# A change to a kernel

A Trainium2 kernel in raw Bass. Each change is traced through the code before it is run; then its result is given, and at the end why.

## The inputs

From the reference program:

~~~python
D_MODEL = 2048
BATCH = 1
SEQ = 512
DEPTH = 2
DEC_BATCH = 8
DEC_SEQ = 4
PAST_LEN = 2048
PAGE_SIZE = 128
WINDOW = 128
ATT_HEAD_DIM = 64
ATT_Q_HEADS = D_MODEL // ATT_HEAD_DIM
ATT_KV_HEADS = 8
ATT_GROUP = ATT_Q_HEADS // ATT_KV_HEADS
ATT_INNER = ATT_Q_HEADS * ATT_HEAD_DIM
ATT_KV_WIDTH = ATT_KV_HEADS * ATT_HEAD_DIM
ATT_BLOCK = WINDOW
ATT_IN_COLS = ATT_INNER + 2 * ATT_KV_WIDTH + ATT_INNER
M_HEADS = 8
M_DV = D_MODEL // M_HEADS
M_DK = M_DV // 2
M_QK_WIDTH = M_HEADS * M_DK
M_INNER = M_HEADS * M_DV
M_CHUNK = 64
M_IN_COLS = 2 * M_QK_WIDTH + 3 * M_INNER + 2 * M_HEADS
N_ATT_LAYERS = (DEPTH + 1) // 2
N_MLSTM_LAYERS = DEPTH // 2
NORM_EPS = 1e-6
kernel_name = "hybrid_swa_sink_mlstm_sandwich_adaln_step"
_drawn_inputs = setup_inputs
def setup_inputs(seed: int = 0) -> dict:
    key = jax.random.key(seed)
    ks = jax.random.split(key, 24)
    f32 = jnp.float32
    w_buf = min(WINDOW, PAST_LEN)
    nrm = lambda k, shape, s=1.0: (jax.random.normal(k, shape, f32) * s).astype(f32)
    b_if_i = nrm(ks[18], (N_MLSTM_LAYERS, M_HEADS), 0.1)
    b_if_f = jnp.broadcast_to(jnp.linspace(3.0, 6.0, M_HEADS, dtype=f32), (N_MLSTM_LAYERS, M_HEADS)) \
        + nrm(ks[19], (N_MLSTM_LAYERS, M_HEADS), 0.1)
    return {
        "x_prompt": nrm(ks[0], (BATCH, SEQ, D_MODEL)),
        "x_sample": nrm(ks[1], (DEC_BATCH, DEC_SEQ, D_MODEL)),
        "c_prompt": nrm(ks[2], (BATCH, D_MODEL)),
        "c_sample": nrm(ks[3], (DEC_BATCH, D_MODEL)),
        "cache_k": nrm(ks[4], (N_ATT_LAYERS, DEC_BATCH, w_buf, ATT_KV_HEADS, ATT_HEAD_DIM)),
        "cache_v": nrm(ks[5], (N_ATT_LAYERS, DEC_BATCH, w_buf, ATT_KV_HEADS, ATT_HEAD_DIM)),
        "state_C": nrm(ks[6], (N_MLSTM_LAYERS, DEC_BATCH, M_HEADS, M_DK, M_DV)),
        "state_n": nrm(ks[7], (N_MLSTM_LAYERS, DEC_BATCH, M_HEADS, M_DK)),
        "state_m": nrm(ks[8], (N_MLSTM_LAYERS, DEC_BATCH, M_HEADS)),
        "w_ada": nrm(ks[9], (DEPTH, D_MODEL, 3 * D_MODEL), 0.5 * D_MODEL ** -0.5),
        "b_ada": nrm(ks[10], (DEPTH, 3 * D_MODEL), 0.02),
        "g_pre": 1.0 + nrm(ks[11], (DEPTH, D_MODEL), 0.02),
        "g_post": 1.0 + nrm(ks[12], (DEPTH, D_MODEL), 0.02),
        "w_in_attn": nrm(ks[13], (N_ATT_LAYERS, D_MODEL, ATT_IN_COLS), D_MODEL ** -0.5),
        "sinks": nrm(ks[14], (N_ATT_LAYERS, ATT_Q_HEADS), 0.5),
        "w_out_attn": nrm(ks[15], (N_ATT_LAYERS, ATT_INNER, D_MODEL), ATT_INNER ** -0.5),
        "w_in_mlstm": nrm(ks[16], (N_MLSTM_LAYERS, D_MODEL, M_IN_COLS), D_MODEL ** -0.5),
        "b_if_mlstm": jnp.concatenate([b_if_i, b_if_f], axis=-1),
        "g_head_mlstm": 1.0 + nrm(ks[20], (N_MLSTM_LAYERS, M_HEADS, M_DV), 0.02),
        "w_out_mlstm": nrm(ks[17], (N_MLSTM_LAYERS, M_INNER, D_MODEL), M_INNER ** -0.5),
    }
def setup_inputs(seed=0):
    import zlib
    import numpy as np
    out = dict(_drawn_inputs(seed))
    spreads = {}
    factors = {'g_post': 5.008, 'g_head_mlstm': 8.0}
    for name, (base, spread) in spreads.items():
        noise = np.random.default_rng([zlib.crc32(name.encode()), seed]).standard_normal(out[name].shape)
        drawn = base * np.exp(spread * noise) if base else spread * noise
        out[name] = __import__('jax').numpy.asarray(drawn.astype(out[name].dtype))
    for name, factor in factors.items():
        out[name] = (out[name] * factor).astype(out[name].dtype)
    return out
~~~

## The kernel

This version passes the check below. Parts that the changes do not touch are left out, as marked.

~~~python
from contextlib import ExitStack
import numpy as np
import concourse.bass as bass
from concourse import mybir
F32 = mybir.dt.float32
F32R = mybir.dt.float32r
ALU = mybir.AluOpType
ACT = mybir.ActivationFunctionType
AX = mybir.AxisListType.X
ds = bass.ds
P = 128
D = 2048
KT = D // P
TP = 512
NB, ND = 8, 4
TS = NB * ND
T = TP + TS
# ... lines 18 to 20 left out
QH, KVH, HD = 32, 8, 64
GR = 4
MH, DK, DV = 8, 128, 256
# ... lines 24 to 43 left out
SQ_PARTS = {(5, 1): range(0, 4), (5, 3): range(4, 8), (6, 1): range(8, 12), (6, 3): range(12, KT)}
STRIPS = 4
RING = 4
PIECES = [(kg, t) for kg in range(4) for t in range(5)]
# ... lines 48 to 58 stand in the diff
    c[:, C_ONE:C_ONE + P] = 1.0
    slopes = (2.0 ** (-8.0 * np.arange(1, QH + 1) / QH)).astype(np.float32)
    c[:, C_SLP:C_SLP + QH] = slopes
    p = np.arange(P)
# ... lines 63 to 76 left out
    j = np.arange(NB * WIN)[None, :]
    dc = t + WIN - j % WIN
    c[:, C_NEGS:C_NEGS + 1024] = np.where((j // WIN == b) & (dc < WIN), -dc, BIG)
    j = np.arange(TS)[None, :]
    dn = t - j % ND
    c[:, C_NEGS + 1024:C_NEGS + 1056] = np.where((j // ND == b) & (dn >= 0), -dn, BIG)
    s, t = np.arange(P)[:, None], np.arange(P)[None, :]
# ... lines 84 to 90 stand in the diff
    out = {}
    for name, size in sizes:
        out[name] = (at, size)
        at += size
    assert at <= ARENA, at
    return out
UW = offsets([(f"strip{i}", SW) for i in range(RING)])
XW = offsets([("x", KT * T), ("sq", 2 * T), ("r", T), ("vec", P)])
# ... lines 99 to 108 stand in the diff
    n = base + c * per + k
    return n if r is None else r * per + n
def fixed(eng, value):
# ... lines 112 to 114 left out
        self.eng, self.sem, self.base, self.k, self.it, self.per = eng, sem, 0, 0, (None, 0), 0
# ... lines 116 to 120 left out
        self.base, self.k, self.it, self.per = self.base + self.k, 0, (reg, 0), per
    def leave(self, iters):
        assert self.k == self.per, f"a loop body has {self.k} steps, not {self.per}"
        self.base, self.k, self.it, self.per = self.base + iters * self.per, 0, (None, 0), 0
def trunk(nc, x_prompt, x_sample, c_prompt, c_sample, cache_k, cache_v, state_C, state_n, state_m,
# ... lines 126 to 128 left out
    with ExitStack() as ctx:
        def sb(name, shape, dt=F32):
            return ctx.enter_context(nc.sbuf_tensor(name, shape, dt))
        def sem(name):
            return ctx.enter_context(nc.semaphore(name))
# ... lines 134 to 143 left out
        fix = sb("fix", [P, C_FIX])
# ... lines 145 to 149 left out
        MX = ctx.enter_context(nc.psum_tensor("MX", [P, 4, 512], F32))
        def area(table, name):
            a, n = table[name]
            return arena[:, a:a + n]
        ident = fix[:, C_ID:C_ID + P]
        ones = fix[:, C_ONE:C_ONE + P]
# ... lines 156 to 166 left out
        vT, vtok = area(A0, "vT"), area(A0, "vtok")
# ... lines 168 to 175 left out
        PT = soft[:, 1024:1536]
        negd, negs = area(A0, "negd"), area(A0, "negs")
        q1, k1, v1 = area(A1, "q"), area(A1, "k"), area(A1, "v").rearrange("p (a t) -> p a t", a=2)
# ... lines 179 to 193 stand in the diff
        qa, qn, emt = area(A1, "qa"), area(A1, "qn"), area(A1, "emt")
        hh = area(A1, "h").rearrange("p (a t) -> p a t", a=2)
        aB = area(A1, "h")[:, 0:TP]
        cs = area(A1, "cs").rearrange("p (b e) -> p b e", b=NB)
        sB = area(A1, "sb").rearrange("p (j t) -> p j t", j=3)
# ... lines 199 to 204 stand in the diff
        LI = area(A1, "h")[GP, 0:T]
        LF = area(A1, "h")[GP, T:2 * T]
        Ub = area(A1, "qa")[GP, :]
        Wr = area(A1, "qn")[GP, :]
        Bc = area(A1, "emt")[GP, :]
        Mr = area(A1, "S")[GP, 0:T]
        tg = area(A1, "D")[GP, 0:16]
        m0s = area(A1, "D")[GP, 16:24]
# ... lines 213 to 261 left out
        gl_in, gate_done = sem("gl_in"), sem("gate_done")
        gate_d, gate_a = sem("gate_d"), sem("gate_a")
        gate_ps, gate_v, gate_cols = sem("gate_ps"), sem("gate_v"), sem("gate_cols")
        tr1_ready, vt_done, wk_done, rb_done = sem("tr1_ready"), sem("vt_done"), sem("wk_done"), sem("rb_done")
        sc1_ready, arg_done, ab_done, emt_done = (sem("sc1_ready"), sem("arg_done"), sem("ab_done"),
                                                  sem("emt_done"))
        Dexp_done, P_done = sem("Dexp_done"), sem("P_done")
        G_ready, sb_done, S_done = sem("G_ready"), sem("sb_done"), sem("S_done")
        dsarg_done, dsexp_done, Ps_done = sem("dsarg_done"), sem("dsexp_done"), sem("Ps_done")
# ... lines 271 to 276 stand in the diff
        cs_in, cs_out, Sp_out = sem("cs_in"), sem("cs_out"), sem("Sp_out")
        nT_ps, nT_done = sem("nT_ps"), sem("nT_done")
        fin_ready, fin_a = sem("fin_ready"), sem("fin_a")
# ... lines 280 to 332 left out
        def _(sp):
# ... lines 334 to 412 left out
            for n, (kg, t) in enumerate(PIECES):
                sp.wait_ge(fin_a, n + 1)
                rows_, cols = (P if t < 4 else TS), slice(512 * kg, 512 * kg + 512)
                dst = y_prompt[0, P * t:P * t + P, cols] if t < 4 else y_sample.rearrange("b t d -> (b t) d")[:, cols]
# ... lines 417 to 421 left out
        def _(pool):
# ... lines 423 to 428 left out
            for t in range(5):
# ... lines 430 to 438 left out
                if t == 1:
                    pool.dma_start(nsink[:, 0:QH], sinks.broadcast_to([P, QH])).then_inc(sink_in, 16)
                    for a in range(2):
                        for bl in range(2):
                            src = sinks.rearrange("o (m a l h) -> (o a l) m h", m=GR, a=2, l=2)[2 * a + bl]
                            p0 = 64 * a + 32 * bl
                            for h in range(2):
                                dst = nsink[p0:p0 + 32, QH + 4 * h:QH + 4 * h + 4]
# ... lines 447 to 455 left out
            pool.dma_start(area(A0, "negd"), const[:, C_NEGD:C_NEGD + 768]).then_inc(mask_in, 16)
            pool.dma_start(area(A0, "negs"), const[:, C_NEGS:C_NEGS + 1056]).then_inc(mask_in, 16)
# ... lines 458 to 462 left out
            def store_kv(it):
# ... lines 464 to 469 left out
                pool.dma_start(nv_p.rearrange(flat)[0][:, ds(m * P, P)], vtok[:, 384:512]).then_inc(kv_stored, 16)
# ... lines 471 to 475 left out
            pool.dma_start(nk_s[0, :, 0:WIN - ND], cache_k[0, :, ND:WIN]).then_inc(kv_stored, 16)
            pool.dma_start(nv_s[0, :, 0:WIN - ND], cache_v[0, :, ND:WIN]).then_inc(kv_stored, 16)
# ... lines 478 to 495 left out
            pool.wait_ge(x_ready, KT)
            pool.dma_start(x_spill, xflat).then_inc(spilled, 16)
            pool.wait_ge(spilled, 32)
# ... lines 499 to 505 stand in the diff
            C_in = state_C[0].rearrange("b h k e -> h k b e")
# ... lines 507 to 514 stand in the diff
                h = c if r is None else r + c
                pool.wait_ge(gate_done, 1)
                pool.wait_ge(S_done, val(0, 1, it, 1))
                pool.dma_start(nC_p.rearrange("o b h k e -> (o b h) k e")[ds(h, 1)].rearrange("o k e -> (o k) e"),
                               S[:, 3, :]).then_inc(Sp_out, 16)
                new, at = fixed(pool, val(0, NB, it, NB)), fixed(pool, h)
                pool.wait_ge(gate_done, 1)
                pool.wait_ge(cnew_done, new)
                pool.dma_start(C_out[ds(at, 1)].rearrange("o k b e -> (o k) b e"), cs).then_inc(cs_out, 16)
                if more:
                    pool.wait_ge(gate_done, 1)
                    pool.wait_ge(cs_out, val(0, 16, it, 16))
                    pool.dma_start(cs, C_in[ds(h + 1, 1)].rearrange("o k b e -> (o k) b e")).then_inc(cs_in, 16)
# ... lines 528 to 535 left out
            pool.wait_ge(cs_out, 16 * MH)
            pool.wait_ge(Sp_out, 16 + 16 * MH)
            pool.wait_ge(head_done, 1 + MH)
# ... lines 539 to 545 left out
        def _(pe):
            mm, tr = pe.matmul, pe.transpose
# ... lines 548 to 590 left out
            tr(MX[:, 2, 0:80], gvec, ident[0:80, 0:80]).then_inc(vec_ps, 1)
# ... lines 592 to 628 left out
            def kv_turn(m):
# ... lines 630 to 636 left out
                tr(MX[0:TS, 1, 2 * P:3 * P], kT[:, P + TP:P + T], ident).then_inc(tv_ready, 1)
# ... lines 638 to 656 left out
            def sample_turn(m, half):
# ... lines 658 to 660 left out
                tr(MX[0:TS, 2, 0:P], SPs[:, 1024:1056], ident).then_inc(ts_ready, 1)
# ... lines 662 to 758 left out
            def out_product(ph, h_base, n, extra={}):
# ... lines 760 to 777 left out
                for f in range(2):
                    last = mm(MX[:, f, 0:HT], ones, rB[:, HT * f:HT * f + HT], start=True, stop=True)
# ... lines 780 to 782 left out
            entry("gate", it0, 0, {}, 2 * KT)
            def gate_turn():
                pe.wait_ge(gate_d, 1)
# ... lines 786 to 792 stand in the diff
                if p == 0:
                    pe.wait_ge(gate_cols, 1)
                    pe.wait_ge(*freed_at("l1", m, L1K.rindex("V")))
                    pe.wait_ge(head_done, val(1, 1, m))
                    for bank, src in ((0, k1), (1, v1[:, 0, :]), (2, v1[:, 1, :])):
# ... lines 798 to 814 stand in the diff
                    pe.wait_ge(arg_done, val(0, 1, m, 1))
                    pe.wait_ge(ab_done, val(0, 1, m, 1))
                    pe.wait_ge(emt_done, val(0, 2, m, 1))
                    for c in range(4):
                        mm(MX[:, 1 + c // 2, DV * (c % 2):DV * (c % 2) + DV], wk[:, c, :], vt1[:, c, :],
                           start=True, stop=True)
# ... lines 821 to 828 stand in the diff
                    for blk in range(2):
                        for c in range(4):
                            o = MX[:, blk, P * c:P * c + P]
                            mm(o, vt1[:, c, P * blk:P * blk + P], Dm[:, P * c:P * c + P],
                               start=True, stop=(c == 0))
                            if c:
                                mm(o, S[:, c - 1, P * blk:P * blk + P], qa[:, P * c:P * c + P],
                                   start=False, stop=True)
                    mm(MX[:, 2, :], ones, Dm[:, :], start=True, stop=False)
                    mm(MX[:, 2, P:TP], ones, qn[:, P:TP], start=False, stop=True).then_inc(num_ready, 1)
# ... lines 839 to 859 stand in the diff
                    pe.wait_ge(hsq_done, val(0, 2, m, 2))
                    mm(MX[:, 0, 0:NB], ks, wbh, start=True, stop=True)
                    for f in range(2):
                        for blk in range(2):
                            last = mm(MX[:, 1 + f, 0:HT], ones, hsq[:, blk, HT * f:HT * f + HT],
                                      start=(blk == 0), stop=(blk == 1))
# ... lines 866 to 881 left out
            def normaliser_turn():
                pe.wait_ge(head_done, 1 + MH)
                tr(MX[0:72, 0, 0:P], nout, ident).then_inc(nT_ps, 1)
# ... lines 885 to 895 left out
        def _(act):
# ... lines 897 to 901 left out
            act.dma_start(fix[:, :], const[:, 0:C_FIX]).then_inc(const_in, 16)
# ... lines 903 to 910 left out
            fn(cT[:, 0:KT * NSEQ], MX[:, 3, 0:KT * NSEQ], ACT.Copy).then_inc(ct_ready, 1)
            def round_hi(ph, it, e, j=0):
# ... lines 913 to 916 left out
                if ph == "gate":
                    fn(w_hi[s][:, :].rearrange("p (k a n) -> p k a n", k=KT, n=32)[:, :, 0:2, 0:8],
                       raw[s][:, 0:KT * 16].rearrange("p (k a n) -> p k a n", k=KT, n=8),
                       ACT.Copy).then_inc(hi_done, 1)
                    return
                fn(w_hi[s][:, :], raw[s][:, :], ACT.Copy).then_inc(hi_done, 1)
            def mod_copy(n):
# ... lines 924 to 926 left out
                fn(misc[0:MROWS, 0:512], PJ[0:MROWS, 2 * pair_of("ada0", n), :], ACT.Copy).then_inc(mod_copied, 1)
# ... lines 928 to 938 left out
            def modulate(l, n):
                act.wait_ge(hs_done, l + 1)
                fn(h_hi[:, :, TP:T], obuf[:, :, TP:T], ACT.Copy).then_inc(hs_hi, 1)
# ... lines 942 to 949 left out
            def split_out(blocks):
                for k in blocks:
                    fn(h_hi[:, k, :], obuf[:, k, :], ACT.Copy).then_inc(hh_hi, 1)
            for e in range(8):
# ... lines 954 to 963 left out
                if e < 5:
# ... lines 965 to 967 left out
                    for b in range(2):
                        fn(xw[:, 4 * b:4 * b + 4, P * e:P * e + n],
                           MX[:, b, 0:4 * n].rearrange("p (k t) -> p k t", k=4), ACT.Copy).then_inc(xe_a, 1)
# ... lines 971 to 974 left out
            def attend(m, p):
                if p == 0:
                    act.wait_ge(tv_ready, val(0, 1, m, 1))
                    act.wait_ge(kv_stored, val(32, 64, m))
                    fn(vtok, MX[:, 0, :], ACT.Copy).then_inc(tv_done, 1)
                    fn(kout, MX[:, 1, 0:P], ACT.Copy).then_inc(tv_done, 1)
                    fn(vks[0:TS, 0:P], MX[0:TS, 1, P:2 * P], ACT.Copy).then_inc(tv_done, 1)
                    fn(vks[0:TS, P:2 * P], MX[0:TS, 1, 2 * P:3 * P], ACT.Copy).then_inc(tv_done, 1)
                if p in (2, 5):
                    half = p // 3
                    act.wait_ge(smax_ready, val(0, 2, m, half + 1))
                    fn(SPs, SPs, ACT.Exp, bias=st[:, 1:2], accum_out=st[:, 2:3]).then_inc(sexp_ready, 1)
                    fn(st[:, 4:5], st[:, 3:4], ACT.Exp).then_inc(sexp_ready, 1)
                if p in (4, 8):
                    half = p // 8
                    act.wait_ge(ts_ready, val(0, 2, m, half + 1))
                    fn(PTs, MX[:, 0:2, :].rearrange("p a t -> p (a t)"), ACT.Copy).then_inc(pts_done, 1)
                    fn(PTn, MX[0:TS, 2, 0:P], ACT.Copy).then_inc(pts_done, 1)
                if 0 <= p - 12 < 16:
                    x = p - 12
                    act.wait_ge(tr_ready, val(0, 16, m, x + 1))
                    fn(PT, MX[:, 2, :], ACT.Copy).then_inc(pt_done, 1)
                if 0 <= p - 10 < 16:
# ... lines 998 to 1004 left out
                    fn(st[:, o + 8:o + 10], st[:, o + 4:o + 6], ACT.Exp).then_inc(pexp_ready, 1)
            def empty0(it, m, e, nq, nz):
# ... lines 1007 to 1022 left out
                if kind == "K":
# ... lines 1024 to 1027 left out
                    fn(two(kS[64:128, P:]), pj(pair, slice(0, 64)), ACT.Copy).then_inc(freed["a"], 1)
                if kind == "V":
                    fn(two(vT), pj(pair), ACT.Copy).then_inc(freed["a"], 1)
# ... lines 1031 to 1058 left out
            def out_product(ph, clear=()):
                def empty(k, used, blk):
# ... lines 1061 to 1065 left out
                    fn(obuf[:, ds(blk, 1), :].rearrange("p o (a t) -> p (o a) t", a=2), pj(pair),
                       ACT.Copy).then_inc(freed["a"], 1)
                def ahead(k, r):
# ... lines 1069 to 1071 left out
                    fn(w_hi[s][:, :], raw[s][:, :], ACT.Copy).then_inc(hi_done, 1)
                for seg in SEGS[ph]:
                    for r, i, k in blocks_of(act, ph, seg):
# ... lines 1075 to 1078 left out
                        else:
# ... lines 1080 to 1083 left out
                            fn(misc[0:MROWS, 0:512], MX[0:MROWS, 2, :], ACT.Copy).then_inc(mod_copied, 1)
# ... lines 1085 to 1099 left out
            fn(two(LI), pj(pair_of("gate", 0), slice(0, 8)), ACT.Copy).then_inc(gate_a, 1)
            fn(two(LF), pj(pair_of("gate", 0), slice(32, 40)), ACT.Copy).then_inc(freed["a"], 1)
            def gates():
                act.wait_ge(gate_v, 1)
                chain(fn(Bc, Bc, ACT.Exp, scale=-1.0))
# ... lines 1105 to 1111 stand in the diff
                h = c if r is None else r + c
                if p == 0:
                    act.wait_ge(tr1_ready, val(0, 1, m, 1))
# ... lines 1115 to 1121 stand in the diff
                    fn(emt[:, 0:TP], MX[:, 3, :], ACT.Exp, scale=-1.0).then_inc(emt_done, 1)
                    act.wait_ge(arg_done, val(0, 1, m, 1))
                    for ch in range(4):
                        dc = Dm[:, P * ch:P * ch + P]
                        fn(dc, dc, ACT.Exp, bias=Uc[:, ds(h + 8 * ch, 1)]).then_inc(Dexp_done, 1)
                if p == 2:
                    act.wait_ge(G_ready, val(0, 1, m, 1))
                    fn(sB, MX[:, 3, P:P + 3 * TS].rearrange("p (j t) -> p j t", j=3), ACT.Copy).then_inc(sb_done, 1)
                    act.wait_ge(dsarg_done, val(0, 1, m, 1))
                    fn(Ds[0:TS, :], Ds[0:TS, :], ACT.Exp, bias=Uc[0:TS, ds(h + 32, 1)]).then_inc(dsexp_done, 1)
                    fn(emt[:, TP:T], sB[:, 2, :], ACT.Exp, scale=-1.0).then_inc(emt_done, 1)
                if p == 4:
# ... lines 1134 to 1139 stand in the diff
                    for blk in range(2):
                        fn(hsq[:, blk, :], hh[:, blk, :], ACT.Square).then_inc(hsq_done, 1)
                if p == 8:
                    act.wait_ge(ms1_done, val(0, 1, m, 1))
                    fn(qa, qa, ACT.Sqrt).then_inc(rt1_done, 1)
            def empty1(it, m, e, seen):
# ... lines 1146 to 1154 left out
                if kind in "QKV":
# ... lines 1156 to 1160 left out
                    dst = {"Q": q1, "K": k1, "V": v1[:, seen, :]}[kind]
# ... lines 1162 to 1183 left out
            act.wait_ge(head_done, MH)
# ... lines 1185 to 1187 left out
            act.wait_ge(head_done, 1 + MH)
# ... lines 1189 to 1199 left out
        def _(dve):
            chain = Chain(dve, dch)
            tt, ts, stt, cp = dve.tensor_tensor, dve.tensor_scalar, dve.scalar_tensor_tensor, dve.tensor_copy
# ... lines 1203 to 1210 left out
            ts(c_rows, c_rows, 0.5, None, ALU.mult).then_inc(ct_rows, 1)
            dve.wait_ge(vec_ps, 1)
            cp(gT[:, :], MX[:, 2, 0:80]).then_inc(g_ready, 1)
            dve.wait_ge(g_ready, 1)
            chain(ts(gT[:, 64:80], gT[:, 64:80], 0.25, None, ALU.mult))
            def split_lo(ph, it, e, j=0):
                s = slot_of(ph, e, j)
                dve.wait_ge(hi_done, unit_no(ph, it, e, j) + 1)
                if ph == "gate":
                    view = "p (k a n) -> p k a n"
                    tt(w_lo[s][:, :].rearrange(view, k=KT, n=32)[:, :, 0:2, 0:8],
                       raw[s][:, 0:KT * 16].rearrange(view, k=KT, n=8),
                       w_hi[s][:, :].bitcast(F32).rearrange(view, k=KT, n=32)[:, :, 0:2, 0:8],
                       ALU.subtract).then_inc(lo_done, 1)
# ... lines 1225 to 1231 left out
            def mean_square(n):
# ... lines 1233 to 1236 left out
                ts(two(rB), MX[:, 0:2, 0:HT], 1.0 / D, EPS, ALU.mult, ALU.add).then_inc(ms_ready, 1)
# ... lines 1238 to 1240 left out
            def gain(l):
                A = modT[:, 48 * l + 16:48 * l + 32, :]
                gp = gT[:, KT * l:KT * l + KT].unsqueeze(2).broadcast_to([P, KT, NSEQ])
                stt(A, A, 1.0, gp, ALU.add, ALU.mult).then_inc(A_ready, 1)
# ... lines 1245 to 1249 left out
            def norm_split(l, n):
# ... lines 1251 to 1259 left out
                tt(x4, x4, per_seq(modT[:, 48 * l:48 * l + 16, 1:NSEQ]), ALU.add).then_inc(hs_done, 1)
# ... lines 1261 to 1274 left out
                tt(h_lo[:, :, TP:T], xs, h_hi[:, :, TP:T].bitcast(F32), ALU.subtract).then_inc(hs_ready, 1)
# ... lines 1276 to 1364 left out
            def attend(m, p):
                if p == 0:
                    dve.wait_ge(ck_ready, val(0, 1, m, 1))
                    for j in range(2):
# ... lines 1369 to 1371 left out
                        cp(ckS[64:128, cols], MX[0:64, 2 + j, :]).then_inc(ck_done, 1)
# ... lines 1373 to 1387 left out
            def empty_z(ph, it, e, blk, nth):
                dve.wait_ge(th_done, nth)
                ob = obuf[:, ds(blk, 1), :].rearrange("p o (a t) -> p (o a) t", a=2)
                stt(ob, ob, 1.0, pj(pair_of(ph, e)), ALU.add, ALU.mult).then_inc(freed["d"], 1)
# ... lines 1392 to 1421 left out
            def out_product(ph, clear=()):
                base = KT if ph == "out0" else 3 * KT
                def ahead(k, r):
                    s = slot_of(ph, k + 1)
                    dve.wait_ge(hi_done, r * 2 + (UNIT0[ph] + k + 2))
                    tt(w_lo[s][:, :], raw[s][:, :], w_hi[s][:, :].bitcast(F32), ALU.subtract).then_inc(lo_done, 1)
                def add(k, r):
# ... lines 1429 to 1431 left out
                    tt(rB, rB, sqb[:, k % 2, :], ALU.add).then_inc(sq_used, 1)
# ... lines 1433 to 1454 left out
            def residual(l, n):
# ... lines 1456 to 1469 left out
                def added(k):
                    dve.wait_ge(y_scaled, k + (KT * l + 1))
                    xk = xw[:, ds(k, 1), 0:TP].rearrange("p o t -> p (o t)")
                    tt(xk, xk, obuf[:, ds(k, 1), 0:TP].rearrange("p o t -> p (o t)"), ALU.add).then_inc(x_ready, 1)
# ... lines 1474 to 1486 left out
            def gates():
                dve.wait_ge(gate_a, 1)
                dve.wait_ge(freed["a"], FREED0["a"]["gate"] + 1)
                dve.wait_ge(gl_in, 96)
# ... lines 1491 to 1493 left out
                tt(Bc, Bc, LF, ALU.max).then_inc(gate_v, 1)
                dve.wait_ge(gate_a, 2)
# ... lines 1496 to 1498 left out
                for ch in range(4):
                    cc = slice(P * ch, P * ch + P)
                    chain(dve.tensor_tensor_scan(Bc[:, cc], orow, LF[:, cc], 0.0, ALU.mult, ALU.add))
                B4 = Bc[:, TP:T].rearrange("p (b t) -> p b t", t=ND)
                F4 = LF[:, TP:T].rearrange("p (b t) -> p b t", t=ND)
                chain(cp(B4[:, :, 0], F4[:, :, 0]))
                for t in range(1, ND):
                    chain(tt(B4[:, :, t], B4[:, :, t - 1], F4[:, :, t], ALU.add))
                chain(tt(Ub, LI, Bc, ALU.subtract))
# ... lines 1508 to 1559 stand in the diff
                       cm.unsqueeze(1).broadcast_to([P, 4, P]), ALU.add).then_inc(arg_done, 1)
                    dve.wait_ge(ab_done, val(0, 1, m, 1))
                    chain(tt(qa[:, 0:TP], q1[:, 0:TP], aB, ALU.mult))
                    dve.wait_ge(Dexp_done, val(0, 4, m, 4))
                    tt(Dm, Dm, MX[:, 0, :], ALU.mult).then_inc(P_done, 1)
                if p == 2:
                    dve.wait_ge(G_ready, val(0, 1, m, 1))
                    dve.wait_ge(sb_done, val(0, 1, m, 1))
                    dve.wait_ge(Sp_out, val(16, 16, m))
# ... lines 1569 to 1576 left out
                    cp(nout[:, ds(h + 64, 1)], nn[:, 3:4]).then_inc(S_done, 1)
                    tt(Ds[0:TS, :], sB[0:TS, 0, :], sm[0:TS, :], ALU.add).then_inc(dsarg_done, 1)
                    chain(tt(qa[:, TP:T], q1[:, TP:T], sB[:, 1, :], ALU.mult))
                    chain(tt(qn[:, TP:T].rearrange("p (b t) -> p b t", t=ND), qa[:, TP:T].rearrange("p (b t) -> p b t", t=ND),
                             nsT[:, :, ds(h, 1)].broadcast_to([P, NB, ND]), ALU.mult))
                    dve.wait_ge(dsexp_done, val(0, 1, m, 1))
                    tt(Ds[0:TS, :], Ds[0:TS, :], MX[0:TS, 3, 64:64 + TS], ALU.mult).then_inc(Ps_done, 1)
                if p == 4:
                    dve.wait_ge(abs_done, val(0, 1, m, 1))
# ... lines 1586 to 1593 stand in the diff
                    chain(dve.reciprocal(qs_, qs_))
                    tt(hh[:, :, TP:T], MX[:, 3, 0:64].rearrange("p (a t) -> p a t", a=2),
                       qs_.unsqueeze(1).broadcast_to([P, 2, TS]), ALU.mult).then_inc(hout_done, 1)
                if p == 7:
# ... lines 1598 to 1604 stand in the diff
                    no = nout[:, 0:64].rearrange("p (b h) -> p b h", b=NB)[:, :, ds(h, 1)].rearrange("p b o -> p (b o)")
                    al = sB[:, 1, :].rearrange("p (b t) -> p b t", t=ND)[:, :, 3]
                    ns = nsT[:, :, ds(h, 1)].rearrange("p b o -> p (b o)")
                    chain(tt(no, ns, al, ALU.mult))
                    chain(tt(no, no, MX[:, 0, 0:NB], ALU.add))
# ... lines 1610 to 1618 left out
            def empty1(it, e, seen):
# ... lines 1620 to 1625 left out
                if kind == "O":
# ... lines 1627 to 1629 left out
                    stt(ob, misc[:, :], 1.0, ob, ALU.add, ALU.mult).then_inc(freed["d"], 1)
            def layer1(it, prev):
                seen = dict.fromkeys("ZOQKV", 0)
                for e in range(len(L1K) + 1):
# ... lines 1634 to 1643 left out
                        gate_maxima()
                    for at, i in ((e - 1, 1), (e, 0)):
                        if 0 <= at < len(L1K):
# ... lines 1647 to 1653 stand in the diff
                layer1((r, 1), (r, 0))
            chain.leave(MH - 1)
            split_out(3, range(7))
            memory((None, MH - 1), 8)
            dve.wait_ge(head_done, 1 + MH)
            split_out(3, range(7, KT))
            dve.wait_ge(nT_ps, 1)
            cp(area(A1, "wk")[0:72, 0:P], MX[0:72, 0, 0:P]).then_inc(nT_done, 1)
# ... lines 1662 to 1684 left out
~~~

## The check

Each version is built for the chip and then run in the instruction-level simulator with its race detector on. The run must end, and the outputs must be finite and agree with the reference within bounds. A version can fail by a data race, a semaphore race, a deadlock, NaN or inf, wrong values, a read of memory that it has not written, or a refusal by the build. The simulator fills memory that was never written with NaN and refuses most reads of bytes that still belong to an earlier tile.

## Change 1, to the kernel above

~~~diff
--- before.py
+++ after.py
@@ -48,11 +48,12 @@
 SW = 4 * 512
 MROWS = 105
 C_ID, C_ONE, C_SLP, C_SLS, C_SEL = 0, 128, 256, 288, 296
-C_FIX = 305
-C_NEGD, C_NEGS = 305, 305 + 768
+C_OH, C_O3, C_SS = 305, 313, 337
+C_FIX = C_SS + 2 * TS
+C_NEGD, C_NEGS = C_FIX, C_FIX + 768
 C_L0 = C_NEGS + 1056
 C_CM, C_SM, C_BM = C_L0, C_L0 + 128, C_L0 + 160
-C_ALL = C_L0 + 168
+C_ALL = C_L0 + 170
 def constants():
     c = np.zeros((P, C_ALL), np.float32)
     c[:, C_ID:C_ID + P] = np.eye(P)
@@ -84,7 +85,17 @@
     c[:, C_CM:C_CM + P] = np.where(s <= t, 0.0, BIG)
     s, t = np.arange(TS)[:, None], np.arange(TS)[None, :]
     c[0:TS, C_SM:C_SM + TS] = np.where((s // ND == t // ND) & (s <= t), 0.0, BIG)
-    c[0:TS, C_BM:C_BM + NB] = (np.arange(TS)[:, None] // ND == np.arange(NB)[None, :])
+    for j in range(4):
+        for s in range(TS):
+            b = s // ND
+            if b % 4 == j:
+                c[32 * j + s, C_BM + b] = 1.0
+                c[32 * j + s, C_BM + NB + b // 4] = 1.0
+                c[32 * j + s, C_SS + TS * (b // 4) + s] = 1.0
+    for j in range(3):
+        for h in range(MH):
+            c[32 * j + h, C_OH + h] = 1.0
+            c[32 * j + h, C_O3 + MH * j + h] = 1.0
     return c
 ARENA = 12520
 def offsets(sizes, at=0):
@@ -99,10 +110,10 @@
 A0 = offsets([("q", 4 * TP), ("qs", P), ("kT", P + T), ("kS", P + T), ("vT", T), ("vtok", TP),
               ("vks", 256), ("kout", P), ("ckraw", 1024), ("cv", 1024), ("ckT", 1024), ("ckS", 1024),
               ("soft", 1536), ("negd", 768), ("negs", 1056)])
-A1 = offsets([("q", T), ("k", T), ("v", 2 * T), ("vtok", 4 * DV), ("wk", 4 * P), ("rows", 3 * T),
+A1 = offsets([("q", T), ("k", T), ("v", 2 * T), ("vtok", 4 * DV), ("wk", 4 * P), ("R", T), ("RB", TP), ("RS", 3 * TS), ("ksv", 3 * P), ("wks", 2 * P), ("wbh", 8), ("wbq", 16),
               ("S", 4 * DV), ("n", 8), ("D", TP), ("qa", T), ("qn", T), ("emt", T), ("h", 2 * T),
               ("cs", NB * DV), ("sb", 3 * TS), ("Ds", TS), ("Uc", 40), ("wc", 40), ("wb", 64),
-              ("nsT", 64), ("nout", 72), ("cm", 128), ("sm", 32), ("bm", 8)])
+              ("nsT", 64), ("nout", 72), ("cm", 128), ("sm", 32), ("bm", 10)])
 SLOW = dict(allow_slow_non_contiguous=True)
 def val(base, per, it, k=0):
     r, c = it
@@ -179,15 +190,15 @@
         hsq = v1
         vt1 = area(A1, "vtok").rearrange("p (c e) -> p c e", c=4)
         wk = area(A1, "wk").rearrange("p (c e) -> p c e", c=4)
-        rows = area(A1, "rows")
-        wks = rows[0:TS, 0:1024].rearrange("p (b e) -> p b e", b=NB)
-        ksv = rows[0:TS, 1024:1408]
+        wks = area(A1, "wks").rearrange("p (c e) -> p c e", c=2)
+        ksv, wbh = area(A1, "ksv"), area(A1, "wbh")
         ks, vs = ksv[:, 0:P], ksv[:, P:3 * P]
-        wbh = rows[0:TS, 1408:1416]
         GP = slice(64, 64 + MH)
-        BP = slice(96, 96 + MH)
-        R = rows[GP, :].rearrange("p (j t) -> p j t", j=3)
-        RB = rows[BP, :].rearrange("p (j t) -> p j t", j=3)
+        Rt, RBt = area(A1, "R"), area(A1, "RB")
+        R = [Rt[32 * j:32 * j + MH, :] for j in range(3)]
+        RB = [RBt[32 * j:32 * j + MH, :] for j in range(3)]
+        RS = area(A1, "RS").rearrange("p (j t) -> p j t", j=3)
+        O3 = fix[:, C_O3:C_O3 + 3 * MH].rearrange("p (j h) -> p j h", j=3)
         S = area(A1, "S").rearrange("p (c e) -> p c e", c=4)
         nn = area(A1, "n")
         Dm = area(A1, "D")
@@ -199,6 +210,7 @@
         Ds = area(A1, "Ds")
         Uc, wc = area(A1, "Uc"), area(A1, "wc")
         wb = area(A1, "wb").rearrange("p (h b) -> p h b", h=MH)
+        wbq = area(A1, "wbq").rearrange("p (h c) -> p h c", h=MH)
         nsT = area(A1, "nsT").rearrange("p (b h) -> p b h", b=NB)
         nout = area(A1, "nout")
         cm, sm, bm = area(A1, "cm"), area(A1, "sm"), area(A1, "bm")
@@ -271,6 +283,7 @@
         num_ready, nums_ready, abs_done, abss_done = (sem("num_ready"), sem("nums_ready"),
                                                       sem("abs_done"), sem("abss_done"))
         hout_done, hsq_done = sem("hout_done"), sem("hsq_done")
+        hp_done, qc_ready, qg_done = sem("hp_done"), sem("qc_ready"), sem("qg_done")
         cu_ready, cnew_done, ss1_ready = sem("cu_ready"), sem("cnew_done"), sem("ss1_ready")
         ms1_done, rt1_done, head_done = sem("ms1_done"), sem("rt1_done"), sem("head_done")
         th_done = sem("th_done")
@@ -499,7 +512,7 @@
             pool.wait_ge(h_ready, 3 * KT)
             pool.dma_start(cm, const[:, C_CM:C_CM + 128]).then_inc(gl_in, 16)
             pool.dma_start(sm, const[:, C_SM:C_SM + 32]).then_inc(gl_in, 16)
-            pool.dma_start(bm, const[:, C_BM:C_BM + 8]).then_inc(gl_in, 16)
+            pool.dma_start(bm, const[:, C_BM:C_BM + 10]).then_inc(gl_in, 16)
             pool.dma_start(m0s, state_m[0].rearrange("b h -> h b"), **SLOW).then_inc(gl_in, 16)
             pool.dma_start(bif, b_if_mlstm.rearrange("o (g h) -> h (o g)", g=2), **SLOW).then_inc(gl_in, 16)
             pool.dma_start(nrow, state_n[0].rearrange("b h d -> (b h) d")).then_inc(gl_in, 16)
@@ -507,8 +520,8 @@
             C_out = nC_s[0].rearrange("b h k e -> h k b e")
             pool.dma_start(cs, C_in[0]).then_inc(cs_in, 16)
             pool.wait_ge(gate_done, 1)
-            pool.dma_start(nm_p.rearrange("o b h -> h (o b)"), R[:, 2, TP - 1:TP], **SLOW).then_inc(Sp_out, 16)
-            pool.dma_start(nm_s[0].rearrange("b h -> h b"), R[:, 2, TP:T].rearrange("p (b t) -> p b t", t=ND)[:, :, 3], **SLOW)\
+            pool.dma_start(nm_p.rearrange("o b h -> h (o b)"), R[2][:, TP - 1:TP], **SLOW).then_inc(Sp_out, 16)
+            pool.dma_start(nm_s[0].rearrange("b h -> h b"), R[2][:, TP:T].rearrange("p (b t) -> p b t", t=ND)[:, :, 3], **SLOW)\
                 .then_inc(out_done, 16)
             def states(it, more):
                 r, c = it
@@ -786,7 +799,10 @@
                 for c in range(5):
                     n = P if c < 4 else TS
                     tr(MX[0:n, 0, 8 * c:8 * c + 8], Ub[:, P * c:P * c + n], ident[GP, 64:72])
-                    tr(MX[0:n, 1, 8 * c:8 * c + 8], Wr[:, P * c:P * c + n], ident[GP, 64:72])
+                    if c < 4:
+                        tr(MX[:, 1, 8 * c:8 * c + 8], Wr[:, P * c:P * c + n], ident[GP, 64:72])
+                for j in range(4):
+                    mm(MX[32 * j:32 * j + 32, 1, 32:40], Wr[:, TP:T], ident[GP, 64:72], start=True, stop=True)
                 pe.wait_ge(gl_in, 96)
                 tr(MX[:, 2, 0:64], nrow, ident[0:64, 0:64]).then_inc(gate_ps, 1)
             def memory(m, p):
@@ -798,17 +814,19 @@
                         for c in range(4):
                             tr(MX[:, bank, P * c:P * c + P], src[:, P * c:P * c + P], ident)
                     for j, src in enumerate((k1, v1[:, 0, :], v1[:, 1, :])):
-                        last = tr(MX[0:TS, 3, P * j:P * j + P], src[:, TP:T], ident)
+                        for i in range(4):
+                            last = mm(MX[32 * i:32 * i + 32, 3, P * j:P * j + P], src[:, TP:T], ident,
+                                      start=True, stop=True)
                     last.then_inc(tr1_ready, 1)
                 if p == 1:
                     pe.wait_ge(wk_done, val(0, 6, m, 6))
                     pe.wait_ge(vt_done, val(0, 3, m, 3))
-                    pe.wait_ge(rb_done, val(0, 1, m, 1))
+                    pe.wait_ge(rb_done, val(0, 2, m, 2))
                     for c in range(4):
                         mm(MX[:, 0, P * c:P * c + P], k1[:, P * c:P * c + P], q1[:, P * c:P * c + P],
                            start=True, stop=True)
                     for j in range(3):
-                        last = mm(MX[:, 1 + j, :], fix[BP, C_ONE:C_ONE + P], RB[:, j, 0:TP],
+                        last = mm(MX[:, 1 + j, :], fix[32 * j:32 * j + MH, C_ONE:C_ONE + P], RB[j],
                                   start=True, stop=True)
                     last.then_inc(sc1_ready, 1)
                 if p == 2:
@@ -821,8 +839,7 @@
                     for c in range(4):
                         mm(MX[:, 3, c:c + 1], wk[:, c, :], ones[:, 0:1], start=True, stop=True)
                     mm(MX[0:TS, 3, 64:64 + TS], k1[:, TP:T], q1[:, TP:T], start=True, stop=True)
-                    mm(MX[:, 3, P:P + 3 * TS], fix[BP, C_ONE:C_ONE + P], RB[:, :, TP:T],
-                       start=True, stop=True).then_inc(G_ready, 1)
+                    mm(MX[:, 3, P:P + 3 * TS], ones[0:GP.stop, :], RS[0:GP.stop], start=True, stop=True)                        .then_inc(G_ready, 1)
                 if p == 4:
                     pe.wait_ge(P_done, val(0, 1, m, 1))
                     pe.wait_ge(S_done, val(0, 1, m, 1))
@@ -839,21 +856,29 @@
                 if p == 5:
                     pe.wait_ge(Ps_done, val(0, 1, m, 1))
                     pe.wait_ge(cs_in, val(0, 16, m, 16))
+                    pe.wait_ge(abs_done, val(0, 1, m, 1))
+                    for b in range(NB):
+                        j, c = b % 4, b // 4
+                        last = mm(MX[32 * j:32 * j + 32, 2, DV * c:DV * c + DV], qa[:, TP:T], cs[:, b, :],
+                                  start=True, stop=True)
+                    last.then_inc(qc_ready, 1)
+                if p == 6:
+                    pe.wait_ge(qg_done, val(0, 1, m, 1))
                     for blk in range(2):
-                        mm(MX[:, 3, TS * blk:TS * blk + TS], vs[:, P * blk:P * blk + P], Ds[0:TS, :],
-                           start=True, stop=False)
-                        for b in range(NB):
-                            mm(MX[:, 3, TS * blk + ND * b:TS * blk + ND * b + ND],
-                               cs[:, b, P * blk:P * blk + P], qa[:, TP + ND * b:TP + ND * b + ND],
-                               start=False, stop=(b == NB - 1))
+                        o = MX[:, 3, TS * blk:TS * blk + TS]
+                        mm(o, vs[0:TS, P * blk:P * blk + P], Ds[0:TS, :], start=True, stop=False)
+                        for c in range(2):
+                            mm(o, Dm[:, DV * c + P * blk:DV * c + P * blk + P], fix[:, C_SS + TS * c:C_SS + TS * c + TS],
+                               start=False, stop=(c == 1))
                     mm(MX[:, 3, 64:64 + TS], ones[0:TS, :], Ds[0:TS, :], start=True, stop=False)
                     mm(MX[:, 3, 64:64 + TS], ones, qn[:, TP:T], start=False, stop=True)\
                         .then_inc(nums_ready, 1)
                 if p == 7:
                     pe.wait_ge(hout_done, val(0, 1, m, 1))
                     for b in range(NB):
-                        last = mm(MX[:, b // 2, DV * (b % 2):DV * (b % 2) + DV], wks[:, b, :], vs,
-                                  start=True, stop=True)
+                        j, c = b % 4, b // 4
+                        rows = slice(32 * j, 32 * j + TS)
+                        last = mm(MX[:, j, DV * c:DV * c + DV], wks[rows, c, :], vs[rows, :], start=True, stop=True)
                     last.then_inc(cu_ready, 1)
                 if p == 8:
                     pe.wait_ge(cnew_done, val(0, NB, m, NB))
@@ -1105,7 +1130,7 @@
                 fn(Bc, Bc, ACT.Ln, bias=1.0).then_inc(gate_a, 1)
             def gate_exps():
                 act.wait_ge(gate_v, 2)
-                fn(R[:, 1, :], R[:, 1, :], ACT.Exp).then_inc(gate_a, 1)
+                fn(R[1], R[1], ACT.Exp).then_inc(gate_a, 1)
                 fn(Wr, Wr, ACT.Exp).then_inc(gate_a, 1)
             def memory(m, p):
                 r, c = m
@@ -1115,7 +1140,7 @@
                     for j in range(2):
                         fn(vt1[:, :, P * j:P * j + P], MX[:, 1 + j, :].rearrange("p (c e) -> p c e", c=4),
                            ACT.Copy).then_inc(vt_done, 1)
-                    fn(ksv, MX[0:TS, 3, 0:3 * P], ACT.Copy).then_inc(vt_done, 1)
+                    fn(ksv, MX[:, 3, 0:3 * P], ACT.Copy).then_inc(vt_done, 1)
                 if p == 1:
                     act.wait_ge(sc1_ready, val(0, 1, m, 1))
                     fn(aB, MX[:, 2, :], ACT.Copy).then_inc(ab_done, 1)
@@ -1134,6 +1159,10 @@
                     act.wait_ge(num_ready, val(0, 1, m, 1))
                     fn(Dm, MX[:, 2, :], ACT.Abs).then_inc(abs_done, 1)
                 if p == 5:
+                    act.wait_ge(qc_ready, val(0, 1, m, 1))
+                    act.wait_ge(hp_done, val(0, 1, m, 1))
+                    fn(Dm, MX[:, 2, :], ACT.Copy).then_inc(qg_done, 1)
+                if p == 6:
                     act.wait_ge(nums_ready, val(0, 1, m, 1))
                     fn(qn[:, TP:T], MX[:, 3, 64:64 + TS], ACT.Abs).then_inc(abss_done, 1)
                     act.wait_ge(hout_done, val(0, 1, m, 1))
@@ -1508,52 +1537,57 @@
             def gate_maxima():
                 orow = fix[GP, C_ONE:C_ONE + P]
                 U4 = Ub[:, TP:T].rearrange("p (b t) -> p b t", t=ND)
+                chain(dve.memset(Rt[0:GP.stop, :], 0.0))
                 chain(dve.memset(tg[:, 0:1], 0.0))
                 for ch in range(4):
                     cc = slice(P * ch, P * ch + P)
                     chain(dve.tensor_tensor_scan(Mr[:, cc], orow, Ub[:, cc], tg[:, ch:ch + 1], ALU.mult, ALU.max))
                     end = P * ch + P - 1
                     chain(tt(tg[:, ch + 1:ch + 2], Bc[:, end:end + 1], Mr[:, end:end + 1], ALU.add))
-                    chain(ts(R[:, 1, cc], Mr[:, cc], tg[:, ch:ch + 1], -1.0, ALU.subtract, ALU.mult))
+                    chain(ts(R[1][:, cc], Mr[:, cc], tg[:, ch:ch + 1], -1.0, ALU.subtract, ALU.mult))
                     chain(ts(Wr[:, cc], Ub[:, cc], Mr[:, end:end + 1], None, ALU.subtract))
                 M4 = Mr[:, TP:T].rearrange("p (b t) -> p b t", t=ND)
                 U4 = Ub[:, TP:T].rearrange("p (b t) -> p b t", t=ND)
                 chain(tt(M4[:, :, 0], m0s, U4[:, :, 0], ALU.max))
                 for t in range(1, ND):
                     chain(tt(M4[:, :, t], M4[:, :, t - 1], U4[:, :, t], ALU.max))
-                chain(tt(R[:, 1, TP:T].rearrange("p (b t) -> p b t", t=ND), m0s.unsqueeze(2).broadcast_to([MH, NB, ND]),
+                chain(tt(R[1][:, TP:T].rearrange("p (b t) -> p b t", t=ND), m0s.unsqueeze(2).broadcast_to([MH, NB, ND]),
                          M4, ALU.subtract))
                 chain(tt(Wr[:, TP:T].rearrange("p (b t) -> p b t", t=ND), U4,
                          M4[:, :, 3:4].broadcast_to([MH, NB, ND]), ALU.subtract))
-                chain(ts(R[:, 0, :], Mr, -1.0, None, ALU.mult))
-                tt(R[:, 2, :], Bc, Mr, ALU.add).then_inc(gate_v, 1)
+                chain(ts(R[0], Mr, -1.0, None, ALU.mult))
+                tt(R[2], Bc, Mr, ALU.add).then_inc(gate_v, 1)
                 dve.wait_ge(gate_v, 2)
                 dve.wait_ge(gate_a, 4)
                 dve.drain().then_inc(gate_d, 1)
                 dve.drain().then_inc(gate_done, 1)
             def gate_columns():
                 dve.wait_ge(gate_ps, 1)
-                for src, dst in ((0, Uc), (1, wc)):
-                    chain(cp(dst[:, 0:32], MX[:, src, 0:32]))
-                    chain(cp(dst[0:TS, 32:40], MX[0:TS, src, 32:40]))
+                chain(cp(Uc[:, 0:32], MX[:, 0, 0:32]))
+                chain(cp(Uc[0:TS, 32:40], MX[0:TS, 0, 32:40]))
+                chain(cp(wc, MX[:, 1, 0:40]))
                 chain(cp(nsT.rearrange("p b h -> p (b h)"), MX[:, 2, 0:64]))
-                chain(tt(wb[0:TS], wc[0:TS, 32:40].unsqueeze(2).broadcast_to([TS, MH, NB]),
-                         bm[0:TS, :].unsqueeze(1).broadcast_to([TS, MH, NB]), ALU.mult))
+                chain(tt(wb, wc[:, 32:40].unsqueeze(2).broadcast_to([P, MH, NB]),
+                         bm[:, 0:NB].unsqueeze(1).broadcast_to([P, MH, NB]), ALU.mult))
+                chain(tt(wbq, wc[:, 32:40].unsqueeze(2).broadcast_to([P, MH, 2]),
+                         bm[:, NB:NB + 2].unsqueeze(1).broadcast_to([P, MH, 2]), ALU.mult))
                 dve.drain().then_inc(gate_cols, 1)
             def memory(m, p):
                 r, c = m
                 h = c if r is None else r + c
                 if p == 0:
-                    ts(rows[BP, :], rows[GP, :], fix[GP, ds(h + (C_ID + 64), 1)], None, ALU.mult).then_inc(rb_done, 1)
+                    ts(RBt[0:GP.stop, :], Rt[0:GP.stop, 0:TP], fix[0:GP.stop, ds(h + C_OH, 1)], None, ALU.mult).then_inc(rb_done, 1)
+                    tt(RS[0:GP.stop], Rt[0:GP.stop, TP:T].unsqueeze(1).broadcast_to([GP.stop, 3, TS]),
+                       O3[0:GP.stop, :, ds(h, 1)].broadcast_to([GP.stop, 3, TS]), ALU.mult).then_inc(rb_done, 1)
                     dve.wait_ge(tr1_ready, val(0, 1, m, 1))
                     for ch in range(4):
                         ts(wk[:, ch, :], MX[:, 0, P * ch:P * ch + P], wc[:, ds(h + 8 * ch, 1)], None, ALU.mult)\
                             .then_inc(wk_done, 1)
                     dve.wait_ge(vt_done, val(0, 3, m, 3))
-                    tt(wks, MX[0:TS, 3, 0:P].unsqueeze(1).broadcast_to([TS, NB, P]),
-                       wb[0:TS, ds(h, 1), :].rearrange("p o b -> p (o b)").unsqueeze(2).broadcast_to([TS, NB, P]),
+                    tt(wks, MX[:, 3, 0:P].unsqueeze(1).broadcast_to([P, 2, P]),
+                       wbq[:, ds(h, 1), :].rearrange("p o c -> p (o c)").unsqueeze(2).broadcast_to([P, 2, P]),
                        ALU.mult).then_inc(wk_done, 1)
-                    cp(wbh, wb[0:TS, ds(h, 1), :].rearrange("p o b -> p (o b)")).then_inc(wk_done, 1)
+                    cp(wbh, wb[:, ds(h, 1), :].rearrange("p o b -> p (o b)")).then_inc(wk_done, 1)
                 if p == 1:
                     dve.wait_ge(sc1_ready, val(0, 1, m, 1))
                     tt(Dm.rearrange("p (c t) -> p c t", c=4), MX[:, 1, :].rearrange("p (c t) -> p c t", c=4),
@@ -1586,8 +1620,9 @@
                     dve.wait_ge(emt_done, val(0, 2, m, 2))
                     chain(tt(Dm, Dm, emt[:, 0:TP], ALU.max))
                     chain(dve.reciprocal(Dm, Dm))
-                    chain(tt(hh[:, :, 0:TP], MX[:, 0:2, :], Dm.unsqueeze(1).broadcast_to([P, 2, TP]), ALU.mult))
-                if p == 5:
+                    tt(hh[:, :, 0:TP], MX[:, 0:2, :], Dm.unsqueeze(1).broadcast_to([P, 2, TP]), ALU.mult)\
+                        .then_inc(hp_done, 1)
+                if p == 6:
                     dve.wait_ge(abss_done, val(0, 1, m, 1))
                     qs_ = qn[:, TP:T]
                     chain(tt(qs_, qs_, emt[:, TP:T], ALU.max))
@@ -1598,7 +1633,7 @@
                     dve.wait_ge(cu_ready, val(0, 1, m, 1))
                     for b in range(NB):
                         stt(cs[:, b, :], cs[:, b, :], sB[:, 1, ND * b + 3:ND * b + 4],
-                            MX[:, b // 2, DV * (b % 2):DV * (b % 2) + DV], ALU.mult, ALU.add).then_inc(cnew_done, 1)
+                            MX[:, b % 4, DV * (b // 4):DV * (b // 4) + DV], ALU.mult, ALU.add).then_inc(cnew_done, 1)
                 if p == 8:
                     dve.wait_ge(ss1_ready, val(0, 1, m, 1))
                     ts(two(qa), MX[:, 1:3, 0:HT], 1.0 / DV, EPS, ALU.mult, ALU.add).then_inc(ms1_done, 1)
@@ -1647,7 +1682,7 @@
                             age, p = memory_points(at, i)
                             if (it, prev)[age] is not None:
                                 memory((it, prev)[age], p)
-            LOOP_M = 1 + (2 + 9 + 2) + 3 + 2 + (2 + 2 + 1)
+            LOOP_M = 1 + (2 + 9 + 2) + 2 + 2 + (2 + 2 + 1)
             layer1((None, 0), None)
             with dve.Fori(0, MH - 1) as r:
                 chain.enter(r, LOOP_M)
~~~

### Trace

1. The hunks, in order.
- Constants: `C_OH`=305, `C_O3`=313, `C_SS`=337, `C_FIX`=401; `C_ALL` gains 2 more columns for `bm`.
- `constants()`: `bm`, `C_SS`, `C_OH`, `C_O3` masks spread over quadrants.
- `A1`: `rows` replaced by `R, RB, RS, ksv, wks, wbh, wbq`; `bm` 10 wide.
- Views: `R[j]`, `RB[j]` at partitions 32j..32j+7; `RS`, `O3`, `wbq`.
- New semaphores `hp_done`, `qc_ready`, `qg_done`.
- Pool: wider `bm` load; `nm_p`, `nm_s` read `R[2]`.
- PE gate turn: four matmuls into bank 1, columns 32:40.
- PE p0: bank 3 in four column tiles. p1: `rb_done` 2 per head, row tiles 0/32/64. p2: K=72 on `RS`.
- PE p5: bank 2. p6: bank 3 from `Dm`. p7: bank j, row tile j.
- ACT: `R[1]` exp, `ksv` over 128 partitions, p5 copy into `Dm`, old p5 becomes p6.
- DVE: memset of `Rt`, `wc/wb/wbq`, `RBt/RS/wks/wbh`, `hp_done` replaces a chain step, p6, p7 banks, `LOOP_M` minus 1.

2. Does `A1` fit? q, k, v, vtok, wk: 544+544+1088+1024+512 = 3712. New block: 544+512+96+384+256+8+16 = 1816, total 5528. S to h: 1024+8+512+3·544+1088 = 4264, total 9792. cs to wb: 2048+96+32+40+40+64 = 2320, total 12112. The rest: 64+72+128+32+10 = 306, total 12418 floats = 49672 bytes against 12520 floats = 50080 bytes; the assert holds by 408 bytes. `fix` grows 384 bytes; the SBUF total cannot be formed. Mask columns end at 313, 337 and 401, and `C_BM+9` = `C_L0+169` lies below `C_ALL`.

3. Is all of `Rt[0:72]` written before it is read? `chain(dve.memset(Rt[0:GP.stop, :], 0.0))` precedes the writes to `R[0]`, `R[1]`, `R[2]`. ACT's exp waits `gate_v` 2; DVE waits `gate_a` 4 and drains before `gate_done`. The arena's earlier tenant is ordered away by `dve.wait_ge(gl_in, 96)`, whose DMAs Pool issues after `spilled` 32 and `h_ready`. The shifted DVE ops take all inputs from partition 64 and only the output moves, so the Trainium skill, "VectorE: DVE Perf Modes", hang case of two inputs in different quadrants is not met. The p0 ops read `Rt` and `fix` both from partition 0.

4. Row selection. Head 0: `C_OH` column is 1 at partitions 0, 32, 64; head 7: 7, 39, 71. `RB[j]` keeps only row h, and ones of K=8 broadcast it into bank 1+j. `RS[p,j,t]` is nonzero only at p = 32j+h, so the K=72 sum gives `R[j][h]`; the multiplied-away rows are finite (zeros or other heads). `rb_done` gains 2 per head; PE waits 2, 8 (m=3), 16 (m=7), which covers `RS` for p2 as well. The overwrite of `RBt` and `RS` for the next head follows DVE's waits on `sc1_ready` and `G_ready`.

5. Do row tiles collide in PSUM? The Trainium skill, "PSUM — Partial Sum Buffer", forbids different row tiles writing one bank at once and allows column tiles. p1: rows 0/32/64 go to banks 1/2/3. p7: b=0 is rows 0, bank 0, columns 0:256; b=3 is rows 96, bank 3; b=4 is rows 0, bank 0, columns 256:512; b=7 is rows 96, bank 3. Within p1, and within p7, each bank has one row tile. Gate turn: transposes and matmuls all use rows 64:72. p0 and p5 are K=128 with column tiles at 0/32/64/96, positions the Trainium skill, "TensorE: Matmul & The Clock Gate", lists as legal. All of these are single `start=True, stop=True` matmuls, so cleared written-bits cost nothing.

6. Gate columns. Bank 1 columns 0:32 come from the transposes and 32:40 from four matmuls covering 128 partitions, so `cp(wc, MX[:, 1, 0:40])` reads written words, after `gate_ps`. `bm` is loaded over all partitions. Token s=21: b=5, j=1, c=1, so partition 53 has `bm[5]`=1 and `bm[9]`=1. `wks[53,1,:]` = k·w, and p7 with b=5 uses `wks[32:64, 1]` and `vs[32:64]`, a replica. DVE reads bank 5%4=1, columns 256:512, which matches. In p8, `ks` and `wbh` are both 128 partitions, and each token appears once in `wb`, so the sum is unchanged.

7. p5 and p6 values. Bank 2 partition 32j+s, column 256c+e, holds qa_s·cs[4c+j][e]; all 128×512 words are written. `C_SS` for s=21 is 1 at partition 53, block c=1, column 21, which picks cs[5]. s=0 picks partition 0, c=0; s=31 picks partition 127, c=1, cs[7]. Groups in bank 3 (columns 0:32, 32:64, 64:96) open and close one after another.

8. Ordering around bank 2 and `Dm`.
- PE p5 overwrites bank 2 after `abs_done` m+1, ACT's p4 read.
- `qa[:, TP:T]` is chained ahead of `Ps_done`; `cs` is covered by `cs_in`.
- ACT overwrites `Dm` after `qc_ready` and `hp_done`, the latter attached to DVE's last read of `Dm`.
- PE p6 reads `Dm` after `qg_done`; bank 3's p2 readers finished before `Ps_done`.
- PE p7 writes banks 0 and 1 after `hp_done` → `qg_done`, bank 2 after `qg_done`, bank 3 after `abss_done` → `hout_done`.
- DVE rewrites `cs` after `cu_ready`, attached to a matmul later than p5; matmuls complete in order.
Each new semaphore has one increment per head and waits m+1: 1, 4, 8.

9. What went with the removed chain step? It ordered `hh[:, :, 0:TP]` before `hout_done`. ACT's Square at p6 now follows its own `hp_done` wait at p5, and later users follow `hsq_done` → `ss1_ready`. Chain steps in p4 drop from 3 to 2, as `LOOP_M` does; the new p0 ops are unchained and p6 keeps its 2.

10. Can the new p6 hang? Waits run PE p5 ← ACT p4, ACT p5 ← PE p5 and DVE p4, PE p6 ← ACT p5, DVE p6 ← ACT's Abs ← PE p6, PE p7 ← DVE p6: each points at an equal or earlier p, with no cycle in the printed lines. `memory_points`, which decides whether p=6 is issued, is left out.

11. `ksv`, `wks`, `wbh` reuse. ACT writes `ksv` after `tr1_ready`; DVE reads bank 3 after `vt_done` 3m+3, so the two engines do not share the bank. `tr1_ready` sits on a matmul issued after PE's `head_done` wait, behind the previous head's p7 and p8 reads.

12. Weighing. No printed line yields a certain fault. The remaining risks are unseen: `memory_points`, the SBUF and semaphore totals. The riskiest new access is ACT's overwrite of `Dm` from bank 2, closed by `act.wait_ge(qc_ready, val(0, 1, m, 1))` and `act.wait_ge(hp_done, val(0, 1, m, 1))`. The version is expected to pass.

Verdict before the run: it passes the check (chance of passing: 72 in 100).

### Result

The version passed the check. It also gave the right result on a Trainium2 chip.

## Why change 1 passed

A near version failed with a data race:

~~~text
PsumBankConflict: PSUM bank conflict (core 0): PE WRITE(MX) and the earlier PE WRITE(MX) both use PSUM bank 7, partitions 0-31, and nothing orders them: the earlier instruction is PE instruction #7541 and engine PE is only synchronized with PE instructions through #7492. PSUM collision: two Tensor Engine matmuls from different row tiles (stationary operands at SBUF partitions 0 and 32, tiling mode 32x128) write the same PSUM bank quadrant (partitions 0-127 and 0-127) without ordering. The PE array runs different row tiles of one tiling mode concurrently; on trn2 this is NRT error 1004 (PSUM_COLLISION) at 4 or more fp32 columns per matmul and silently wrong sums at 1-2 columns.
[cut]
~~~

From that version to this one (the hunks that bear on the fault; 2 others are left out):

~~~diff
--- before.py
+++ after.py
@@ -96,4 +96,5 @@
         for h in range(MH):
             c[32 * j + h, C_OH + h] = 1.0
+            c[32 * j + h, C_O3 + MH * j + h] = 1.0
     return c
 ARENA = 12520
@@ -197,4 +198,6 @@
         R = [Rt[32 * j:32 * j + MH, :] for j in range(3)]
         RB = [RBt[32 * j:32 * j + MH, :] for j in range(3)]
+        RS = area(A1, "RS").rearrange("p (j t) -> p j t", j=3)
+        O3 = fix[:, C_O3:C_O3 + 3 * MH].rearrange("p (j h) -> p j h", j=3)
         S = area(A1, "S").rearrange("p (c e) -> p c e", c=4)
         nn = area(A1, "n")
@@ -819,10 +822,10 @@
                     pe.wait_ge(wk_done, val(0, 6, m, 6))
                     pe.wait_ge(vt_done, val(0, 3, m, 3))
-                    pe.wait_ge(rb_done, val(0, 1, m, 1))
+                    pe.wait_ge(rb_done, val(0, 2, m, 2))
                     for c in range(4):
                         mm(MX[:, 0, P * c:P * c + P], k1[:, P * c:P * c + P], q1[:, P * c:P * c + P],
                            start=True, stop=True)
                     for j in range(3):
-                        last = mm(MX[:, 1 + j, :], fix[32 * j:32 * j + MH, C_ONE:C_ONE + P], RB[j][:, 0:TP],
+                        last = mm(MX[:, 1 + j, :], fix[32 * j:32 * j + MH, C_ONE:C_ONE + P], RB[j],
                                   start=True, stop=True)
                     last.then_inc(sc1_ready, 1)
@@ -832,12 +835,10 @@
                     pe.wait_ge(emt_done, val(0, 2, m, 1))
                     for c in range(4):
-                        if c < 3:
-                            mm(MX[:, 3, P + TS * c:P + TS * c + TS], fix[32 * c:32 * c + MH, C_ONE:C_ONE + P],
-                               RB[c][:, TP:T], start=True, stop=True)
                         mm(MX[:, 1 + c // 2, DV * (c % 2):DV * (c % 2) + DV], wk[:, c, :], vt1[:, c, :],
                            start=True, stop=True)
                     for c in range(4):
                         mm(MX[:, 3, c:c + 1], wk[:, c, :], ones[:, 0:1], start=True, stop=True)
-                    mm(MX[0:TS, 3, 64:64 + TS], k1[:, TP:T], q1[:, TP:T], start=True, stop=True).then_inc(G_ready, 1)
+                    mm(MX[0:TS, 3, 64:64 + TS], k1[:, TP:T], q1[:, TP:T], start=True, stop=True)
+                    mm(MX[:, 3, P:P + 3 * TS], ones[0:GP.stop, :], RS[0:GP.stop], start=True, stop=True)                        .then_inc(G_ready, 1)
                 if p == 4:
                     pe.wait_ge(P_done, val(0, 1, m, 1))
@@ -1576,5 +1577,7 @@
                 h = c if r is None else r + c
                 if p == 0:
-                    ts(RBt[0:GP.stop, :], Rt[0:GP.stop, :], fix[0:GP.stop, ds(h + C_OH, 1)], None, ALU.mult).then_inc(rb_done, 1)
+                    ts(RBt[0:GP.stop, :], Rt[0:GP.stop, 0:TP], fix[0:GP.stop, ds(h + C_OH, 1)], None, ALU.mult).then_inc(rb_done, 1)
+                    tt(RS[0:GP.stop], Rt[0:GP.stop, TP:T].unsqueeze(1).broadcast_to([GP.stop, 3, TS]),
+                       O3[0:GP.stop, :, ds(h, 1)].broadcast_to([GP.stop, 3, TS]), ALU.mult).then_inc(rb_done, 1)
                     dve.wait_ge(tr1_ready, val(0, 1, m, 1))
                     for ch in range(4):
~~~

The weakest place is the p == 2 broadcast of the three sample-token rows into `MX[:, 3, P:P + 3 * TS]`. The change moves `R[j]` and `RB[j]` to partitions 0, 32 and 64, so one matmul per row means three row tiles. The Trainium skill, "PSUM — Partial Sum Buffer", states that different row tiles must not write one bank at once; the message states the same rule.

The near version looped `mm(MX[:, 3, P + TS * c:P + TS * c + TS], fix[32 * c:32 * c + MH, C_ONE:C_ONE + P], RB[c][:, TP:T], ...)` for c = 0, 1, 2: one bank, 32 columns each, no semaphore between them. The message names stationary operands at partitions 0 and 32, which in this loop are c = 0 and c = 1 (#7541 the earlier). The race detector did not count the interleaved `wk` matmul as ordering them.

This version issues one matmul, `mm(MX[:, 3, P:P + 3 * TS], ones[0:GP.stop, :], RS[0:GP.stop], ...)`, with K = 72 from partition 0. `O3` masks `RS` so that block j keeps only partition 32j+h, and `pe.wait_ge(rb_done, val(0, 2, m, 2))` covers the `RS` write. The remaining row-tiled groups, p == 1 and p == 7, give each row tile its own bank. The near version on a chip: not run.

The trace in hindsight. One statement is false: step 5 says that the gate turn's transposes and matmuls all use rows 64:72, but `tr(MX[:, 2, 0:64], nrow, ident[0:64, 0:64])` uses rows 0:64; it is the only printed gate-turn write to bank 2, so the conclusion stands. Step 5 decided it, applying the row-tile rule to p1, p7 and the gate turn; step 4 checked the `RS` values and the `rb_done` counts 2, 8, 16. Step 5 never listed the p2 matmul into `MX[:, 3, ...]`, the place the near version broke, so the single K=72 matmul was not checked against the row-tile rule; step 12 named the `Dm` overwrite as riskiest instead. Step 3's "after `spilled` 32 and `h_ready`" assumed what those counts cover, which is left out. Steps 2 and 10 left the SBUF total and `memory_points` open; the build, the simulator pass and the correct chip result settle those and the semaphore total.

To carry over. When a change spreads small-K stationary operands over start partitions 0, 32, 64 or 96, list every matmul that uses them with its PSUM bank and quadrants. Two row tiles of one tiling mode writing one bank quadrant need a wait or an explicit drain between them, separate banks or quadrants, or a single start partition, as in a merge into one masked matmul.
